# A change to a kernel

A Trainium2 kernel in Tile. Each change is traced through the code before it is run; then its result is given, and at the end why.

## The inputs

From the reference program:

~~~python
D_MODEL = 1024
BATCH = 1
SEQ = 256
DEPTH = 1
CHUNK = 64
D_MIX = 2 * D_MODEL
SSD_WIDTH = D_MIX // 2
SSD_HEAD_DIM = 64
SSD_HEADS = SSD_WIDTH // SSD_HEAD_DIM
SSD_GROUPS = 2
SSD_HPG = SSD_HEADS // SSD_GROUPS
SSD_STATE = 128
SSD_CONV = 4
SSD_CONV_CH = SSD_WIDTH + 2 * SSD_GROUPS * SSD_STATE
SC_WIDTH = D_MIX - SSD_WIDTH
SC_GROUP_DIM = 64
SC_GROUPS = SC_WIDTH // SC_GROUP_DIM
SC_CONV = 3
IN_COLS = SSD_WIDTH + SSD_CONV_CH + SSD_HEADS + 3 * SC_WIDTH
N_EXPERT_GROUPS = 4
EXPERTS_PER_GROUP = 8
N_EXPERTS = N_EXPERT_GROUPS * EXPERTS_PER_GROUP
TOP_K_IN_GROUP = 2
D_FF_EXPERT = D_MODEL // 2
EXPERT_BLOCK = 128
EPS = 1e-6
D_MIX_2 = D_MODEL
D_LRU = D_MIX_2 // 2
LRU_BLOCKS = 8
LRU_BLOCK = D_LRU // LRU_BLOCKS
CONV_WIDTH = 4
LRU_C = 8.0
GLA_HEADS = 4
GLA_DV = (D_MIX_2 - D_LRU) // GLA_HEADS
GLA_DK = GLA_DV // 2
GLA_K = GLA_HEADS * GLA_DK
GLA_V = GLA_HEADS * GLA_DV
GATE_RANK = 16
GATE_TAU = 16.0
D_FF = ((8 * D_MODEL // 3 + 255) // 256) * 256
def setup_inputs(seed=0):
    out = dict(first_inputs(seed))
    for name, value in second_inputs(seed + 1).items():
        if name != "x":
            out[name + "_2"] = value
    return out
def setup_inputs(seed=0):
    import zlib
    import numpy as np
    out = dict(_drawn_inputs(seed))
    spreads = {}
    factors = {'norm1_2': 2.931,
     'lru_ba_2': 42.729,
     'lru_bi_2': 33.63,
     'gla_b_alpha_2': 8.0,
     'gla_norm_2': 6.733,
     'norm2_2': 4.272,
     'final_norm_2': 7.755,
     'conv_b_2': 4.27}
    for name, (base, spread) in spreads.items():
        noise = np.random.default_rng([zlib.crc32(name.encode()), seed]).standard_normal(out[name].shape)
        drawn = base * np.exp(spread * noise) if base else spread * noise
        out[name] = __import__('jax').numpy.asarray(drawn.astype(out[name].dtype))
    for name, factor in factors.items():
        out[name] = (out[name] * factor).astype(out[name].dtype)
    return out
~~~

## The kernel

This version passes the check below. Parts that the changes do not touch are left out, as marked.

~~~python
from collections import deque
from contextlib import ExitStack
import concourse.bass as bass
import concourse.tile as tile
from concourse import mybir
from concourse._compat import with_exitstack
F32 = mybir.dt.float32
F32R = mybir.dt.float32r
I32 = mybir.dt.int32
BF16 = mybir.dt.bfloat16
AF = mybir.ActivationFunctionType
ALU = mybir.AluOpType
AX = mybir.AxisListType
PSUM = bass.MemoryType.PSUM
D = 1024
T = 256
NE = 32
CAP = 32
EPS = 1e-6
# ... lines 20 to 35 left out
def kernel_body(ctx: ExitStack, tc: tile.TileContext, *aps, dbg=None, stage=9):
    nc = tc.nc
    A = dict(zip(_INS, aps))
    out = aps[len(_INS)]
    V, S, P, G = nc.vector, nc.scalar, nc.tensor, nc.gpsimd
# ... lines 41 to 43 left out
    const = ctx.enter_context(tc.tile_pool(name="const", bufs=1, reuse_waits="tile"))
    ring = ctx.enter_context(tc.tile_pool(name="ring", bufs=RING))
    split = ctx.enter_context(tc.tile_pool(name="split", bufs=1, reuse_waits="tile"))
    big = ctx.enter_context(tc.tile_pool(name="big", bufs=1, reuse_waits="tile"))
    ctx.enter_context(tc.manual_schedule())
    small = ctx.enter_context(tc.tile_pool(name="small", bufs=2))
    pa = ctx.enter_context(ExitStack())
    work = pa.enter_context(tc.tile_pool(name="pa", bufs=1, reuse_waits="tile"))
    x_in = A["x"].rearrange("o (a p) d -> p (o a) d", p=128)
    h = big.tile([128, 2, D], F32, name="h")
# ... lines 54 to 56 left out
    G.iota(iot, pattern=[[1, 128]], base=0, channel_multiplier=-1)
    ident = const.tile([128, 128], F32, name="ident")
    V.tensor_scalar(ident, iot, 0.0, None, op0=ALU.is_equal)
    identb = const.tile([128, 128], BF16, name="identb")
    V.tensor_scalar(identb, iot, 0.0, None, op0=ALU.is_equal)
    after = const.tile([128, 128], BF16, name="after")
    V.tensor_scalar(after, iot, 0.0, -1.0e30, op0=ALU.is_lt, op1=ALU.mult)
    strict = const.tile([128, 128], F32, name="strict")
    V.tensor_scalar(strict, iot, 0.0, None, op0=ALU.is_gt)
# ... lines 66 to 68 left out
    def gain_rows(nm, eng=None):
        t = big.tile([128, D], F32, name="gain", tag="gain", bufs=2)
        ap = A[nm]
        (eng or nc.sync).dma_start(t, bass.AP(tensor=ap.tensor, offset=ap.offset, ap=[[0, 128], [1, D]]))
# ... lines 73 to 90 left out
    c_gn = r2.add(vec("gla_norm_2"), 1)
# ... lines 92 to 97 left out
    def more_raw(pool, n):
        raws.update(i=0, pool=pool, n=n)
# ... lines 100 to 103 left out
            return ring.tile(shape, F32, name="raw", tag="raw")
# ... lines 105 to 111 left out
    def raw_rows(ap, k0, n=4):
        t = raw_tile([128, 4, D])
# ... lines 114 to 133 left out
    G.iota(wfirst, pattern=[[-1, NE]], base=NE, channel_multiplier=0, allow_small_or_imprecise_dtypes=True)
    slots = const.tile([128, 128], F32, name="slots")
    G.iota(slots, pattern=[[1, 128]], base=-FAR, channel_multiplier=0, allow_small_or_imprecise_dtypes=True)
    fold = const.tile([64, 32], F32, name="fold")
    cols1 = const.tile([128, 128], F32, name="cols1")
    cols2 = const.tile([128, 128], F32, name="cols2")
# ... lines 140 to 153 left out
    def rsqrt_of(v, y, tmp, steps=3):
        V.tensor_scalar(tmp.bitcast(I32), v.bitcast(I32), 1, None, op0=ALU.logical_shift_right)
        V.tensor_scalar(y.bitcast(I32), tmp.bitcast(I32), -1.0, MAGIC, op0=ALU.mult, op1=ALU.add)
        for _ in range(steps):
            V.scalar_tensor_tensor(tmp, y, -0.5, y, op0=ALU.mult, op1=ALU.mult)
            V.tensor_tensor(tmp, tmp, v, op=ALU.mult)
            V.scalar_tensor_tensor(y, tmp, 1.5, y, op0=ALU.add, op1=ALU.mult)
    def token_rstd(src, scratch):
# ... lines 162 to 166 left out
        V.tensor_scalar(v, ss, 1.0 / D, EPS, op0=ALU.mult, op1=ALU.add)
        y = small.tile([128, 2], F32, name="y")
        tmp = small.tile([128, 2], F32, name="tmp")
        rsqrt_of(v, y, tmp)
# ... lines 171 to 177 left out
        V.tensor_scalar(t.bitcast(I32), v.bitcast(I32), 1, None, op0=ALU.logical_shift_right)
# ... lines 179 to 185 left out
    def to_channels(src, tiles, hi, lo):
        for a, n, _ in HALF:
# ... lines 188 to 192 left out
            S.activation(hi[:, ks, ts], pt, AF.Copy)
            V.tensor_tensor(lo[:, ks, ts], pt, hi[:, ks, ts].bitcast(F32), op=ALU.subtract)
# ... lines 195 to 197 left out
    def across_mm(dg, dst, p):
        P.matmul(p, ones, dg.rearrange("p a b -> p (a b)"), start=True, stop=True)
        S.activation(dst, p, AF.Copy)
    lo_on = [V]
    def hilo(src, shape, bufs=4):
        hi = split.tile([128, 1024], F32R, name="hi", tag="hi", bufs=bufs)
        lo = split.tile([128, 1024], F32R, name="lo", tag="lo", bufs=bufs)
        n = shape[0] * shape[1]
        hv = hi[:, :n].rearrange("p (a b) -> p a b", a=shape[0])
        lv = lo[:, :n].rearrange("p (a b) -> p a b", a=shape[0])
        S.activation(hv, src, AF.Copy)
        lo_on[0].tensor_tensor(lv, src, hv.bitcast(F32), op=ALU.subtract)
# ... lines 210 to 216 left out
    def at(i, f, *args):
        due.setdefault(i, []).append((f, args))
    def later(n, f, *args):
        at(cur[0] + n, f, *args)
    pre = {}
    def at_pre(i, f, *args):
        pre.setdefault(i, []).append((f, args))
    def later_pre(n, f, *args):
        at_pre(cur[0] + n, f, *args)
    def run_units(units, ahead=2, ready=(), pool=lambda i: False):
        n = len(units)
        ready = list(ready)
        while len(ready) < min(ahead, n):
            ready.append(units[len(ready)][0]())
        prev = None
        for i in range(n):
            cur[0] = i
            lo_on[0] = G if pool(i + ahead) else V
            if len(ready) <= i + ahead < n:
                ready.append(units[i + ahead][0]())
            for f, args in pre.pop(i, []):
                f(*args)
            res = units[i][1](ready[i])
            ready[i] = None
            if prev:
                prev()
            for f, args in due.pop(i, []):
                f(*args)
            prev = (lambda f=units[i][2], r=res: f(r)) if units[i][2] else None
        lo_on[0] = V
        cur[0] = n
        if prev:
            prev()
        while due or pre:
            cur[0] = min([*due, *pre])
            for f, args in pre.pop(cur[0], []) + due.pop(cur[0], []):
                f(*args)
# ... lines 254 to 258 left out
        S.activation(u, u, AF.Exp, scale=-1.0)
        for f in log1p_steps(u, dst):
            f()
    def conv_taps(dst, o, w, n):
        S.activation(dst, o, AF.Copy, scale=w(n - 1))
# ... lines 264 to 266 left out
    wg, wu, wd = A["w_gate"][0], A["w_up"][0], A["w_down"][0]
    EW = {}
    eloads = deque((e, m) for e in range(NE) for m in "gud")
    def load_expert():
        if eloads:
            e, m = eloads.popleft()
            if m == "d":
                EW[e, m] = raw_rows(wd[e], 0)
            else:
                t = raw_tile([128, 8, 512])
                nc.sync.dma_start(t, (wg if m == "g" else wu)[e].rearrange("(k p) c -> p k c", p=128))
                EW[e, m] = t
            if not eloads:
                more_raw(None, 0)
        elif skip:
            skip.pop()
        else:
            load_next2()
# ... lines 285 to 291 stand in the diff
            loads2.append((("fo", c // 2), 0))
    loads2.append((("fo", 5), 0))
    def load_next2():
        if loads2:
            nm, c0 = loads2.popleft()
            if nm[0] == "wo":
                R2[nm] = raw_rows(wo2, 4 * nm[1])
            elif nm[0] == "fo":
                R2[nm] = raw_rows(wfo, 4 * nm[1], min(4, NF - 4 * nm[1]))
            elif nm[0] == "fi":
                t = R2[nm] = raw_tile([128, 8, 2, 256])
                for i in range(2):
                    c0 = i * 128 * NF + nm[1] * 256
                    nc.sync.dma_start(t[:, :, i, :], wfi[:, c0:c0 + 256].rearrange("(k p) c -> p k c", p=128))
            else:
                R2[nm] = raw_cols("w_in_2", c0)
    def piece_split(e, j):
        return hilo(EW[e, "g" if j < 4 else "u"][:, 2 * (j % 4):2 * (j % 4) + 2, :], (2, 512))
    wo = A["w_out"][0]
# ... lines 311 to 317 left out
    pend = deque([("bc", 2048), ("xs0", 1024), ("xs1", 1536),
                  ("c0", 3600), ("v0", 4624), ("b0", 2576), ("c1", 4112), ("v1", 5136), ("b1", 3088),
                  ("z0", 0), ("z1", 512), (2, None), (3, None), (0, None), (1, None)])
    def load_next():
        if pend:
            nm, c0 = pend.popleft()
            R[nm] = raw_cols("w_in", c0, 4 if nm == "bc" else 1) if c0 is not None else raw_rows(wo, 4 * nm)
# ... lines 325 to 328 left out
    with ExitStack() as pp:
        psp = pp.enter_context(tc.tile_pool(name="psA0", bufs=1, space=PSUM, reuse_waits="tile"))
        xn = work.tile([128, 2, D], F32, name="xn", tag="xdt")
        norm_rows(xn, h, gmix)
        to_channels([xn[:, a, :] for a in range(2)], lambda a, n: psp.tile([128, 4, 128], F32, name="tp", tag="tp", bufs=4), hnh, hnl)
    ps = psum_a.enter_context(tc.tile_pool(name="psA", bufs=1, space=PSUM, reuse_waits="tile"))
    sums = ps.tile([64, T], F32, name="sums")
    def col_unit(src, c0, after, m=128):
        def sp():
            return hilo(src()[:, :, c0:c0 + m], (8, m))
        def mm(w):
            o = ps.tile([128, T], F32, name="mm", tag="mm", bufs=3)
            for k in range(8):
                mm3(o[:m], w[0][:, k, :], w[1][:, k, :], hnh[:, k, :], hnl[:, k, :], k == 0, k == 7)
            return o
        return sp, mm, after
# ... lines 345 to 355 left out
    def turned(dst_shape, rows):
        n = rows.shape[0]
        pt = ps.tile(dst_shape, F32, name="tp", tag="tp")
# ... lines 359 to 361 left out
    def turned_back(tok, n):
        pt = ps.tile([16, T], F32, name="tp", tag="tp")
# ... lines 364 to 368 left out
    def dt_a():
        S.activation(nega, alog, AF.Exp)
        V.tensor_copy(ts32[0], turned([128, 2, 16], dtx))
        later(1, dt_b)
    def dt_b():
        softplus_parts(ts32[0], ts32[1], ts32[2])
        later(1, dt_c)
    def dt_c():
# ... lines 377 to 379 left out
        later(1, dt_d)
    def dt_d():
# ... lines 382 to 385 left out
        later(1, dt_e)
    def dt_e():
        S.activation(ach[0:16, :], ac, AF.Copy)
        V.tensor_tensor(ach[32:48, :], ac, ach[0:16, :].bitcast(F32), op=ALU.subtract)
# ... lines 390 to 393 left out
    def turn_rows(rows, cols, r0, n):
        tr = ps.tile([128, 128], F32, name="tp", tag="tp")
        P.transpose(tr[:, :n], rows[r0:r0 + n, :], ident[r0:r0 + n, r0:r0 + n])
        V.tensor_copy(cols[:, r0:r0 + n], tr[:, :n])
    def after_xbc(dst, t):
        def f(o):
            acc = work.tile([128, T], F32, name="cacc", bufs=2)
            conv_taps(acc, o, lambda j: cols1[:, c_cw + 12 * j + t:c_cw + 12 * j + t + 1], 4)
            later(1, lambda: S.activation(dst, acc, AF.Silu, bias=cols1[:, c_cb + t:c_cb + t + 1]))
            if t == 11 or t in (3, 7):
                load_next()
        return f
    cb = work.tile([128, 2, 384], F32, name="cb")
    def do_cb(g):
        p = ps.tile([128, 384], F32, name="tp", tag="tp")
        P.matmul(p[:, 0:256], bc[:, g, 0:128], bc[:, 2 + g, :], start=True, stop=True)
        P.matmul(p[:, 256:384], bc[:, g, 128:256], bc[:, 2 + g, 128:256], start=True, stop=True)
        S.activation(cb[:, g, :], p, AF.Copy)
    xdt = {}
    def do_xdt(j):
        if j == 0:
            xdt["t"] = work.tile([128, 2, D], F32, name="xdt", tag="xdt")
        p = ps.tile([128, 2, 128], F32, name="tp", tag="tp")
# ... lines 417 to 423 left out
    def do_decay(j):
        e = work.tile([128, 2, 384], F32, name="ed", bufs=3)
        for i in range(2):
            hd = 2 * j + i
            p = ps.tile([128, 384], F32, name="acb", tag="acb", bufs=2)
            sl = sel[:, hd:hd + 1].to_broadcast([64, 128])
# ... lines 430 to 433 left out
            for b, r in enumerate((2, 4, 3)):
                s = slice(b * 128, (b + 1) * 128)
                S.activation(e[:, i, s], p[:, s], AF.Exp, bias=tmaj[:, r, hd:hd + 1])
# ... lines 437 to 447 left out
    def do_ysq(j):
# ... lines 449 to 455 left out
        later(1, sm)
    def after_z(j):
        def f(o):
            z = work.tile([128, T], F32, name="cacc", bufs=2)
            S.activation(z, o, AF.Silu)
            V.tensor_tensor(xs[:, j, :], xs[:, j, :], z, op=ALU.mult)
            later(1, do_ysq, j)
            if j % 4 == 3:
                load_next()
        return f
    sst = {}
    def rows_rstd(src, n, c, key):
        v = work.tile([16, T], F32, name="rr" + key)
        sst[key] = v
        S.activation(v[:n], src, AF.Copy, scale=1.0 / c)
        def mid():
            V.tensor_scalar(ts32[0][:, :, :n], turned([128, 2, 16], v[:n])[:, :, :n], EPS, None, op0=ALU.add)
            rsqrt_of(ts32[0][:, :, :n], ts32[1][:, :, :n], ts32[2][:, :, :n])
        def end():
            S.activation(v[:n], turned_back(ts32[1], n)[:n], AF.Copy)
        later(1, mid)
        later(2, end)
    def do_ssd_scale(g):
        p = ps.tile([128, T], F32, name="tp", tag="tp")
# ... lines 480 to 483 left out
    def make_selb():
        sst["selb"] = selb = work.tile([16, D], F32, name="selb", tag="bc")
        G.tensor_copy(selb.rearrange("p (h c) -> p h c", h=16),
# ... lines 487 to 496 left out
    def after_c(j):
        def f(o):
            if j % 4 == 0:
                scc["t"] = work.tile([128, 4, T], F32, name="scc", tag="scc")
            S.activation(scc["t"][:, j % 4, :], o, AF.Copy)
            if j % 4 == 3:
                load_next()
        return f
    def after_v(j):
        def f(o):
            u = scc["t"][:, j % 4, :]
            V.tensor_tensor(u, u, o, op=ALU.mult)
            later(1, conv_taps, sc[:, j, :], u,
                  lambda i: cols1[:, c_scw + 8 * i + j:c_scw + 8 * i + j + 1], 3)
            if j % 4 == 3:
                load_next()
        return f
    def after_b(j):
        def f(o):
            V.tensor_tensor(sc[:, j, :], sc[:, j, :], o, op=ALU.mult)
            later(1, do_scsq, j)
            if j % 4 == 3:
                load_next()
        return f
    def do_scsq(j):
# ... lines 522 to 527 left out
        later(1, sm)
# ... lines 529 to 531 left out
    units = [col_unit(src("bc"), t * 128, after_xbc(bc[:, t, :], 8 + t)) for t in range(4)]
    units.append(col_unit(lambda: wdt, 0, after_dt, m=16))
    units += [col_unit(src(f"xs{t // 4}"), (t % 4) * 128, after_xbc(xs[:, t, :], t)) for t in range(8)]
    for hf in range(2):
        for nm, mk in (("c", after_c), ("v", after_v), ("b", after_b)):
            units += [col_unit(src(f"{nm}{hf}"), i * 128, mk(hf * 4 + i)) for i in range(4)]
    units += [col_unit(src(f"z{j // 4}"), (j % 4) * 128, after_z(j)) for j in range(8)]
# ... lines 539 to 561 left out
    def split_rows(m, g):
        if g == 0:
            yhi[m] = work.tile([128, 8, T], F32R, name="yhi", tag=("hnh", "xdt")[m])
            if m == 0:
                lo = work.tile([128, 8, T], F32R, name="ylo", tag="hnl")
# ... lines 567 to 573 left out
    def row_unit(k, i):
        def sp():
            return hilo(R[k // 4][:, k % 4:k % 4 + 1, :], (1, D))
        def mm(w):
# ... lines 578 to 618 left out
        G.tensor_tensor(gains[2], gains[2], gains[1], op=ALU.mult)
# ... lines 620 to 627 left out
    mx = mx_stack.enter_context(tc.tile_pool(name="mx", bufs=1, reuse_waits="tile"))
# ... lines 629 to 636 left out
    L = ps.tile([128, 2, 36], F32, name="L", tag="acb", bufs=2)
# ... lines 638 to 643 left out
            pt = ps.tile([128, 4, 128], F32, name="tp", tag=("mm", "tp", "mm", "yp")[2 * a + n], bufs=(3, 1, 3, 1)[2 * a + n])
# ... lines 645 to 694 left out
    og, o1, o2 = t1(4, "og"), t1(NE, "o1"), t1(NE, "o2")
    el, At = t1(NE, "el"), t1(NE, "At")
    gl = L[:, :, 0:4]
# ... lines 698 to 731 left out
        V.tensor_scalar(g1, d, 1.0, None, op0=ALU.add)
        V.tensor_tensor(g1, g1, gw, op=ALU.mult)
        V.reciprocal(g1, g1)
        V.tensor_tensor(g2, g1, d, op=ALU.mult)
# ... lines 736 to 740 left out
    with ExitStack() as pp:
# ... lines 742 to 767 left out
        V.tensor_tensor(ex, gl, bcl(mg, 4), op=ALU.subtract)
        V.tensor_tensor(d, m2, m1, op=ALU.subtract)
        HS = {}
        def gather(g, hf):
            if g == 0:
                p = ps.tile([128, 4, 128], F32, name="gp", tag="mm", bufs=3)
# ... lines 774 to 785 left out
            S.activation(xv[:, :, :, 0:32], src, AF.Copy)
            V.tensor_tensor(xv[:, :, :, 32:64], src, xv[:, :, :, 0:32].bitcast(F32), op=ALU.subtract)
        P1, PY = {}, {}
        def piece(e, j):
            x0 = 64 * (e % 4)
            def mm(w):
# ... lines 792 to 800 left out
            return (lambda: piece_split(e, j)), mm, None
        def evac(e, i):
            t = mx.tile([64, 512], F32, name=f"p1s{i}")
            S.activation(t, P1[e, i], AF.Copy)
            P1[e, i] = t
        def turn(e):
# ... lines 807 to 811 left out
            sg = mx.tile([128, 4, 32], F32, name="sg", bufs=1)
            S.activation(sg, p[:, :, 0:32], AF.Silu)
            HS[e] = mx.tile([128, 4, 32], F32, name="hs", bufs=1)
            V.tensor_tensor(HS[e], sg, p[:, :, 32:64], op=ALU.mult)
# ... lines 816 to 825 left out
        def y_out(g):
            yh = split.tile([128, D], F32R, name="hi", tag="hi", bufs=4)
            yl = split.tile([128, D], F32R, name="lo", tag="lo", bufs=4)
            gs = CT[g][1]
            for n in range(2):
                ns = slice(n * 512, (n + 1) * 512)
                S.activation(yh[:, ns], PY[g][n], AF.Copy, scale=gs)
                V.scalar_tensor_tensor(yl[:, ns], PY[g][n], gs, yh[:, ns].bitcast(F32), op0=ALU.mult, op1=ALU.subtract)
            ysb[g] = yh, yl
        def combine(g, a, after=None):
# ... lines 836 to 843 left out
        def overflow():
            mr_stack.close()
            over = nc.values_load(cmax[0:1, 0:1], min_val=0, max_val=T)
            with tc.If(over > CAP), ExitStack() as ov:
                op_ = ov.enter_context(tc.tile_pool(name="ov", bufs=1))
                ow = ov.enter_context(tc.tile_pool(name="ow", bufs=2))
                def block(e, base):
# ... lines 851 to 870 left out
                    for nm, w in (("og", wg), ("ou", wu)):
# ... lines 872 to 880 left out
                    sg = op_.tile([128, 512], F32, name="osg")
                    S.activation(sg, pgu[0], AF.Silu)
                    V.tensor_tensor(sg, sg, pgu[1], op=ALU.mult)
                    p = ps.tile([128, 4, 128], F32, name="gp", tag="gp")
                    for f in range(4):
                        P.transpose(p[:, f, :], sg[:, f * 128:(f + 1) * 128], ident)
                    ht = op_.tile([128, 4, 128], F32, name="oht")
                    V.tensor_copy(ht, p)
                    y = op_.tile([128, D], F32, name="oy")
# ... lines 890 to 914 left out
        X2, early2 = {}, []
        def pools2():
            hn = ctx.enter_context(tc.tile_pool(name="hn", bufs=1, side="right", reuse_waits="tile"))
            X2["pool"] = ExitStack()
            xc = X2["pool"].enter_context(tc.tile_pool(name="xc", bufs=1, side="right", reuse_waits="tile"))
            X2["hi"], X2["lo"] = [hn.tile([128, 8, T], F32R, name=f"hn{i}") for i in "hl"]
            X2["g"], X2["x"] = [xc.tile([128, 2, D], F32, name=n) for n in ("g2", "xn2")]
            X2["sh"], X2["sg"] = [small.tile([128, 2, 2], F32, name=f"s{i}") for i in "hg"]
        def start2(a, n, ns):
            (V if a else G).tensor_tensor(X2["x"][:, a, ns], h[:, a, ns], gains[2][:, ns], op=ALU.mult)
            if not a:
                S.activation(X2["g"][:, a, ns], h[:, a, ns], AF.Square, accum_out=X2["sh"][:, a, n:n + 1])
        def split2(n):
            for _ in range(n):
                early2.append(hilo(*([(wz2, (8, 16))] + [(R2["kq"][:, :, 256 + j * 128:384 + j * 128], (8, 128))
                                                         for j in range(2)])[len(early2)]))
# ... lines 931 to 933 left out
        ps = pp.enter_context(tc.tile_pool(name="psE", bufs=1, space=PSUM, reuse_waits="tile"))
# ... lines 935 to 944 left out
        for e in range(NE):
            b = 8 * (e + 1)
            at(b - 4, evac, e, 0)
            at(b, evac, e, 1)
# ... lines 949 to 960 left out
        run_units([piece(e, j) for e in range(NE) for j in range(8)], ready=early)
        split2(1)
        to_channels([X2["x"][:, a, :] for a in range(2)], lambda a, n: ps.tile([128, 4, 128], F32, name="tp", tag=("p1", "p1", "p2", "gp")[2 * a + n],
                                                  bufs=(2, 2, 1, 1)[2 * a + n]), X2["hi"], X2["lo"])
        g2 = X2["g"]
        for a, n, ns in HALF:
            if a:
                S.activation(g2[:, a, ns], h[:, a, ns], AF.Square, accum_out=X2["sh"][:, a, n:n + 1])
        for a, n, ns in HALF:
            G.tensor_tensor(g2[:, a, ns], h[:, a, ns], gains[1][:, ns], op=ALU.mult)
            S.activation(X2["x"][:, a, ns], g2[:, a, ns], AF.Square, accum_out=X2["sg"][:, a, n:n + 1])
# ... lines 972 to 974 left out
    if stage == 2:
        X2["pool"].close()
        return
    with ExitStack() as pc:
        hnh, hnl = X2["hi"], X2["lo"]
        gains += [gain_rows("norm2_2", nc.gpsimd), gain_rows("final_norm_2", nc.gpsimd)]
        mix = ExitStack()
        mw = mix.enter_context(tc.tile_pool(name="mw", bufs=1, reuse_waits="tile"))
        rsb = mw.tile([128, T], F32, name="rsb")
        v1, v2, y1, y2, t2 = [small.tile([128, 2], F32, name=f"w{i}") for i in range(5)]
        dg = mw.tile([128, 2, 128], F32, name="dg", tag="sq2", bufs=2)
        def scales2():
            V.tensor_tensor(v1, X2["sh"][:, :, 0], X2["sh"][:, :, 1], op=ALU.add)
            V.tensor_tensor(v2, X2["sg"][:, :, 0], X2["sg"][:, :, 1], op=ALU.add)
            V.tensor_scalar(v1, v1, 1.0 / D, EPS, op0=ALU.mult, op1=ALU.add)
            V.tensor_scalar(t2, v1, EPS, None, op0=ALU.mult)
            V.scalar_tensor_tensor(v2, v2, 1.0 / D, t2, op0=ALU.mult, op1=ALU.add)
            rstd_chain(v2, y2, t2)
            across(y2, dg)
        def rows2_():
            rstd_chain(v1, y1, t2)
            for a in range(2):
                V.tensor_scalar(h[:, a, :], X2["g"][:, a, :], y1[:, a:a + 1], None, op0=ALU.mult)
            dump("x2", h)
        psm = ExitStack()
        ps = psm.enter_context(tc.tile_pool(name="psC", bufs=1, space=PSUM, reuse_waits="tile"))
        def buf(name, tag=None, dt=F32):
            return mw.tile([128, 4, T], dt, name=name, tag=tag or name)
        wab = [mw.tile([128, 4, 128], F32, name=f"wab{i}", tag=f"wab{i}") for i in range(2)]
        for t, src_ in zip(wab, (wa2, wi2)):
            G.memset(t, 0.0)
            for s in range(2):
                r = slice(s * 64, (s + 1) * 64)
                G.tensor_copy(t[r, :, r], src_[r])
        diag = mw.tile([128, 128], F32, name="diag")
        G.memset(diag, 0.0)
        for s in range(2):
            G.memset(diag[s * 64:(s + 1) * 64, s * 64:(s + 1) * 64], 1.0)
        cmask = mw.tile([128, T], F32, name="cmask")
        G.memset(cmask, 1.0)
        G.memset(cmask.rearrange("p (c t) -> p c t", c=4)[:, :, 0:1], 0.0)
# ... lines 1016 to 1025 stand in the diff
            def f(o):
                def w(j):
                    return cols2[:, c_cw2 + 4 * j + t:c_cw2 + 4 * j + t + 1]
                a = xf[:, t, :]
                x = rg[:, t, :]
                V.tensor_tensor(x, o, rsb, op=ALU.mult)
                def first():
                    S.activation(a, x, AF.Identity, scale=w(3), bias=cols2[:, c_cb2 + t:c_cb2 + t + 1])
                def rest():
                    for j in (2, 1, 0):
                        s = 3 - j
# ... lines 1037 to 1051 stand in the diff
            G.tensor_tensor(ix[:, t, :], ix[:, t, :], xf[:, t, :], op=ALU.mult)
        def lru_exp():
# ... lines 1054 to 1080 stand in the diff
        eb = mw.tile([128, 2, 4], F32, name="eb")
        c4 = "p j (c t) -> p j c t"
# ... lines 1083 to 1103 stand in the diff
                V.tensor_tensor_scan(zu[:, j, :], cmask, zb[:, j, :], 0.0, op0=ALU.mult, op1=ALU.add)
            bv = zu.rearrange(c4, c=4)
            be = bv[:, :, :, 63:64]
            V.tensor_tensor(za.rearrange(c4, c=4), be.to_broadcast([128, 2, 4, 64]), bv, op=ALU.subtract)
            later(1, lambda: [S.activation(za, za, AF.Exp, scale=1.0 / 16),
                              S.activation(eb.unsqueeze(3), be, AF.Exp, scale=1.0 / 16)])
            later(2, kq_decay)
        def kq_decay():
            V.tensor_tensor(kd, kd, za, op=ALU.mult)
            V.tensor_tensor(qd.rearrange(c4, c=4), qs.rearrange(c4, c=4),
                            eb.unsqueeze(3).to_broadcast([128, 2, 4, 64]), op=ALU.mult)
        def after_k(j):
            return lambda o: V.tensor_tensor(kd[:, j, :], o, rsb, op=ALU.mult)
        def after_q(j):
            def f(o):
                V.scalar_tensor_tensor(qs[:, j, :], o, 0.125, rsb, op0=ALU.mult, op1=ALU.mult)
                if j == 1:
                    load_next2()
            return f
        def k_turn():
            p = ps.tile([128, 2, 256], F32, name="tp", tag="tp")
            for a in range(2):
# ... lines 1126 to 1132 stand in the diff
            def mm(w):
                if i == 0:
                    Z["v"] = [ps.tile([128, 512], F32, name="op", tag="op", bufs=2) for _ in range(2)]
                for a in range(2):
                    ts = slice(a * 128, (a + 1) * 128)
                    for kk in range(2):
                        k = 2 * i + kk
                        P.matmul(Z["v"][a], hnh[:, k, ts], w[0][:, kk, :], start=(k == 0), stop=False)
                        P.matmul(Z["v"][a], hnh[:, k, ts], w[1][:, kk, :], start=False, stop=False)
                        P.matmul(Z["v"][a], hnl[:, k, ts], w[0][:, kk, :], start=False, stop=(k == 7))
            def af(_):
                for a in range(2):
                    S.activation(vt[:, a, :], Z["v"][a], AF.Copy, scale=y2[:, a:a + 1])
                load_next2()
# ... lines 1147 to 1155 stand in the diff
                         vt[r, c // 2, hd * 128:(hd + 1) * 128], start=True, stop=True)
            def fin():
                if c == 0:
                    V.tensor_copy(st[1], p)
                else:
# ... lines 1161 to 1186 stand in the diff
            r = slice((hd % 2) * 64, (hd % 2) * 64 + 64)
            j = hd // 2
            p = ps.tile([128, T], F32, name="op", tag="op", bufs=2)
            for a in range(2):
                P.matmul(p[:, a * 128:(a + 1) * 128], vt[:, a, hd * 128:(hd + 1) * 128], sT[a][:, hd, :],
                         start=(a == 0), stop=False)
            for c in range(1, 4):
                P.matmul(p[:, c * 64:(c + 1) * 64], st[c][r, j, :], qd[r, j, c * 64:(c + 1) * 64],
                         start=False, stop=(c == 3))
            sq = mw.tile([128, T], F32, name="sq2", bufs=2)
            def evac():
                S.activation(sq, p, AF.Square)
                V.tensor_scalar(Z["og"][:, hd, :], p, cols2[:, c_gn:c_gn + 1], None, op0=ALU.mult)
            def sums_():
# ... lines 1201 to 1208 stand in the diff
            S.activation(Z["nv"], Z["ss"], AF.Copy, scale=1.0 / 128)
        def gla_norm1():
# ... lines 1211 to 1234 stand in the diff
            if k == 0:
                for i, (a, n, _) in enumerate(HALF):
                    po[a, n] = ps.tile([128, 512], F32, name="po", tag=tags[i], bufs=3 if tags[i] == "mm" else 2)
            for a in range(2):
                ts = slice(a * 128, (a + 1) * 128)
                for n in range(2):
                    ns = slice(n * 512, (n + 1) * 512)
# ... lines 1242 to 1251 stand in the diff
        def src2(nm):
            return lambda: R2[nm]
# ... lines 1254 to 1284 stand in the diff
        at(4, more_bufs)
# ... lines 1286 to 1293 stand in the diff
        to_channels(x3, lambda a, n: ps.tile([128, 4, 128], F32, name="tp", tag=("tp", "tq", "ss", "mm")[2 * a + n],
                                             bufs=(1, 1, 1, 3)[2 * a + n]), hnh, hnl)
        psm.close()
        mix.close()
        dump("x3", h)
        late = pc.enter_context(tc.tile_pool(name="late", bufs=1, reuse_waits="tile"))
        xn = late.tile([128, 2, D], F32, name="xn3")
        rsb = late.tile([128, T], F32, name="rsb3")
        dg = late.tile([128, 2, 128], F32, name="dg3")
        junk = late.tile([128, 512], F32, name="junk")
        def squares():
            for a, n, ns in HALF:
                S.activation(junk, h[:, a, ns], AF.Square, accum_out=X2["sh"][:, a, n:n + 1])
        def mean_rstd():
            V.tensor_tensor(v1, X2["sh"][:, :, 0], X2["sh"][:, :, 1], op=ALU.add)
            V.tensor_scalar(v1, v1, 1.0 / D, EPS, op0=ALU.mult, op1=ALU.add)
            rstd_chain(v1, y1, t2)
        squares()
        with ExitStack() as pp:
            ps = pp.enter_context(tc.tile_pool(name="psF", bufs=1, space=PSUM, reuse_waits="tile"))
            sgf, actf = {}, {}
            def gate_unit(f):
                def after(o):
                    t = sgf[f] = late.tile([128, T], F32, name="sgf", bufs=3)
                    V.tensor_tensor(t, o, rsb, op=ALU.mult)
                    def silu():
                        S.activation(t, t, AF.Silu)
                        G.tensor_tensor(t, t, rsb, op=ALU.mult)
                    later(1, silu)
                return col_unit(lambda: R2["fi", f // 2][:, :, 0, :], (f % 2) * 128,
                                after if f else lambda o: later(1, after, o))
            def up_unit(f):
                def after(o):
                    later(1, gated, o)
                    if f % 2 == 1:
                        load_next2()
                def gated(o):
                    t = sgf.pop(f)
                    V.tensor_tensor(t, t, o, op=ALU.mult)
                    later(1, act_split, f, t)
                return col_unit(lambda: R2["fi", f // 2][:, :, 1, :], (f % 2) * 128,
                                after if f else lambda o: later(1, after, o))
            def act_split(f, t):
                hi = late.tile([128, T], F32R, name="ah", bufs=5)
                lo = late.tile([128, T], F32R, name="al", bufs=5)
                S.activation(hi, t, AF.Copy)
                V.tensor_tensor(lo, t, hi.bitcast(F32), op=ALU.subtract)
                actf[f] = hi, lo
            def out_unit(f):
                def mm(w):
                    rows_mm(f, NF, *actf.pop(f), w, ("po", "po", "pp", "pp"))
                    if f % 4 == 3:
                        load_next2()
                return (lambda: hilo(R2["fo", f // 4][:, f % 4:f % 4 + 1, :], (1, D))), mm, None
            units = []
            for f in range(NF):
                units += [gate_unit(f), up_unit(f)]
                if f >= 3:
                    units.append(out_unit(f - 3))
            units += [out_unit(NF - 3), out_unit(NF - 2), out_unit(NF - 1)]
            at(0, lambda: [mean_rstd(), across(y1, dg)])
            at_pre(2, lambda: across_mm(dg, rsb, ps.tile([128, T], F32, name="rsp", tag="rsp")))
            run_units(units, ready=early3)
            for a, n, ns in HALF:
                V.tensor_tensor(h[:, a, ns], h[:, a, ns], po[a, n], op=ALU.add)
                G.tensor_tensor(xn[:, a, ns], h[:, a, ns], gains[4][:, ns], op=ALU.mult)
# ... lines 1360 to 1362 left out
        for a, n, ns in HALF:
            if n == 0:
                S.activation(xn[:, a, ns], xn[:, a, ns], AF.Copy, scale=y1[:, a:a + 1])
# ... lines 1366 to 1374 left out
def kernel(**inputs):
# ... lines 1376 to 1382 left out
    for name in _INS:
        a = _np.ascontiguousarray(inputs[name])
        arrays[f"in_{name}_dram"] = a
        args.append(nc.dram_tensor(f"in_{name}_dram", a.shape, _mybir.dt.from_np(a.dtype), kind="ExternalInput").ap())
    for i, (shape, dtype) in enumerate(_OUTS):
        dt = _mybir.dt.from_np(_np.dtype(dtype))
        args.append(nc.dram_tensor(f"out_{i}_dram", shape, dt, kind="ExternalOutput").ap())
# ... lines 1390 to 1393 left out
~~~

## The check

Each version is built for the chip and then run in the instruction-level simulator with its race detector on. The run must end, and the outputs must be finite and agree with the reference within bounds. A version can fail by a data race, a semaphore race, a deadlock, NaN or inf, wrong values, a read of memory that it has not written, or a refusal by the build. The simulator fills memory that was never written with NaN and refuses most reads of bytes that still belong to an earlier tile. Tile gives a tile its slot at its first write; tiles of one tag take their slots in the order in which the code first writes them, while other ready work may be reordered; a deadlock over slots is found when the kernel is built. The race detector takes semaphore waits and drains, with what follows from them, as order. Queue order serves between TensorE's matmuls and transposes, except in the row-tile case below; on another engine it does not order a compute instruction's write after an earlier compute instruction's read, whatever the distance. It also counts as data races, when nothing orders them, two engines on one PSUM bank and 32-partition quadrant, reads included; two matmuls from different row tiles of one tiling mode into one bank and quadrant; and two Pool instructions in which different Q7 cores both read or both write the same 16 partitions, the cores being counted from each operand's start partition. A wait on an engine's compute instruction covers its earlier compute instructions. Most reads of SBUF or PSUM bytes last written under another tensor's name are refused, padding included.

## Change 1, to the kernel above

~~~diff
--- before.py
+++ after.py
@@ -285,7 +285,7 @@
     wo2, wfi, wfo = A["w_out_2"][0], A["w_ffn_in_2"][0], A["w_ffn_out_2"][0]
     skip = [0, 0]
     R2 = {}
-    loads2 = deque([("kq", 1024), ("lx", 0), ("v", 1536), ("lg", 512), ("g", 2048), (("wo", 0), 0), (("wo", 1), 0)])
+    loads2 = deque([("kq", 1024), ("v", 1536), ("lx", 0), ("g", 2048), ("lg", 512), (("wo", 1), 0), (("wo", 0), 0)])
     for c in range(11):
         loads2.append((("fi", c), 0))
         if c % 2 == 1:
@@ -1016,10 +1016,10 @@
         xf, rg, ix = [buf(n) for n in ("xf", "rg", "ix")]
         al = s2 = gl = vt = None
         def more_bufs():
-            nonlocal al, s2, gl, vt
+            nonlocal al, s2, vt
             X2["pool"].close()
             mw2 = mix.enter_context(tc.tile_pool(name="mw2", bufs=1, side="right", reuse_waits="tile"))
-            al, s2, gl, vt = [mw2.tile([128, 4, T], F32, name=n, tag=n) for n in ("al", "s2", "gl", "vt")]
+            al, s2, vt = [mw2.tile([128, 4, T], F32, name=n, tag=n) for n in ("al", "s2", "vt")]
             vt = vt.rearrange("p (a c) t -> p a (c t)", a=2)
             X2["mw2"] = mw2
         def after_lx(t):
@@ -1037,15 +1037,15 @@
                         V.scalar_tensor_tensor(a[:, s:], x[:, :T - s], w(j), a[:, s:], op0=ALU.mult, op1=ALU.add)
                 later(1, first)
                 later(1, rest)
-                later(2, gate_mm, t)
+                later_pre(3, gate_mm, t)
                 if t == 3:
                     load_next2()
             return f
         def gate_mm(t):
-            p = ps.tile([128, 2, T], F32, name="tp", tag=("tp", "tq")[t % 2])
+            p = ps.tile([128, 2, T], F32, name="tp", tag="tq")
             for i in range(2):
                 P.matmul(p[:, i, :], wab[i][:, t, :], xf[:, t, :], start=True, stop=True)
-            later(1, gate_act, t, p)
+            later(0, gate_act, t, p)
         def gate_act(t, p):
             for i, (dst, c) in enumerate(((rg, c_ba), (ix, c_bi))):
                 S.activation(dst[:, t, :], p[:, i, :], AF.Sigmoid, bias=cols2[:, c + t:c + t + 1])
@@ -1054,27 +1054,32 @@
             for t in range(4):
                 S.activation(al[:, t, :], rg[:, t, :], AF.Exp, scale=sp8[:, 4 + t:5 + t])
                 S.activation(rg[:, t, :], rg[:, t, :], AF.Tanh, scale=sp8[:, t:t + 1])
-        def lru_sqrt():
-            V.tensor_tensor(s2, al, al, op=ALU.mult)
+            G.tensor_tensor(s2, al, al, op=ALU.mult)
+        def lru_q():
             V.scalar_tensor_tensor(s2, s2, 1.0, rg, op0=ALU.add, op1=ALU.mult)
+        def lru_u():
             S.activation(s2, s2, AF.Sqrt)
-        def lru_u():
             G.tensor_tensor(s2, s2, ix, op=ALU.mult)
         def lru_scan(t):
             V.tensor_tensor_scan(rg[:, t, :], al[:, t, :], s2[:, t, :], 0.0, op0=ALU.mult, op1=ALU.add)
         act = {}
         def after_lg(t):
             def f(o):
+                nonlocal gl
+                if t == 0:
+                    gl = X2["mw2"].tile([128, 4, T], F32, name="gl", tag="gl")
                 V.tensor_tensor(gl[:, t, :], o, rsb, op=ALU.mult)
-                later(1, lambda: S.activation(gl[:, t, :], gl[:, t, :], AF.Gelu_apprx_tanh))
                 if t == 3:
                     load_next2()
             return f
+        def lru_gelu():
+            S.activation(gl, gl, AF.Gelu_apprx_tanh)
         def lru_out(t):
             if t == 0:
                 act["lh"], act["ll"] = [X2["mw2"].tile([128, 4, T], F32R, name="l" + n, tag=n) for n in ("al", "s2")]
             V.tensor_tensor(gl[:, t, :], gl[:, t, :], rg[:, t, :], op=ALU.mult)
             S.activation(act["lh"][:, t, :], gl[:, t, :], AF.Copy)
+        def lru_lo(t):
             V.tensor_tensor(act["ll"][:, t, :], gl[:, t, :], act["lh"][:, t, :].bitcast(F32), op=ALU.subtract)
         zs = mw.tile([16, T], F32, name="zs", tag="zs")
         zb, zu, za, kd, qs, qd = [mw.tile([128, 2, T], F32, name=n, tag=n) for n in ("zb", "zu", "za", "kd", "qs", "qd")]
@@ -1083,21 +1088,21 @@
         Z = {}
         def after_z(o):
             later(1, lambda: V.tensor_tensor(zs, o[:16], rsb[:16], op=ALU.mult))
-            later(2, zf)
+            later_pre(2, zf)
         def zf():
             Z["p"] = p = ps.tile([128, 2, T], F32, name="tp", tag="tp")
             for j in range(2):
                 P.matmul(p[:, j, :], wal[:, j * 128:(j + 1) * 128], zs, start=True, stop=True)
-            later(1, zexp)
+            later(0, zexp)
         def zexp():
             for j in range(2):
                 V.tensor_scalar(zb[:, j, :], Z["p"][:, j, :], cols2[:, c_gb + j:c_gb + j + 1], None, op0=ALU.add)
             S.activation(zu, zb, AF.Abs)
             S.activation(zu, zu, AF.Exp, scale=-1.0)
             poly = log1p_steps(zu, za)
-            for i in range(3):
-                later(1 + i, lambda fs=poly[4 * i:4 * i + 4]: [f() for f in fs])
-            later(4, la)
+            for i, (b, e) in enumerate(((0, 3), (3, 6), (6, 8), (8, 10))):
+                later(1 + i, lambda fs=poly[b:e]: [f() for f in fs])
+            later(5, la)
         def la():
             V.scalar_tensor_tensor(zb, zb, 0.0, za, op0=ALU.min, op1=ALU.subtract)
             for j in range(2):
@@ -1126,7 +1131,7 @@
                 for j in range(2):
                     P.transpose(p[:, a, j * 128:(j + 1) * 128], kd[:, j, a * 128:(a + 1) * 128], ident)
             Z["kdt"] = mw.tile([128, 2, T], F32, name="kdt", tag="zb")
-            later(1, V.tensor_copy, Z["kdt"], p)
+            later(0, V.tensor_copy, Z["kdt"], p)
         def v_unit(i):
             def sp():
                 return hilo(R2["v"][:, 2 * i:2 * i + 2, :], (2, 512))
@@ -1147,9 +1152,9 @@
             return sp, mm, af if i == 3 else None
         st = [None] + [mw.tile([128, 2, 128], F32, name=f"st{c}") for c in range(1, 4)]
         sT = {}
-        def update(c, tag):
+        def update(c):
             r = slice((c % 2) * 64, (c % 2) * 64 + 64)
-            p = ps.tile([128, 2, 128], F32, name="tp", tag=tag)
+            p = ps.tile([128, 2, 128], F32, name="tp", tag="tp")
             for hd in range(4):
                 o0 = (hd % 2) * 64
                 P.matmul(p[o0:o0 + 64, hd // 2, :], Z["kdt"][r, c // 2, hd * 64:(hd + 1) * 64],
@@ -1161,26 +1166,34 @@
                     for j in range(2):
                         V.scalar_tensor_tensor(st[c + 1][:, j, :], st[c][:, j, :], eb[:, j, c:c + 1], p[:, j, :],
                                                op0=ALU.mult, op1=ALU.add)
-            later(1, fin)
+            later(0, fin)
         def scores(a):
-            sT[a] = mw.tile([128, 4, 128], F32, name="sT", tag=f"wab{a}")
+            if a == 0:
+                t = X2["mw2"].tile([128, 8, 128], F32, name="sT", tag="gl")
+                sT.update({i: t[:, 4 * i:4 * i + 4, :] for i in range(2)})
             ts = slice(a * 128, (a + 1) * 128)
             for s in range(2):
                 p = ps.tile([128, 2, 128], F32, name="sc", tag=("tq", "ss")[s])
                 r = slice(s * 64, s * 64 + 64)
                 for j in range(2):
                     P.matmul(p[:, j, :], kd[r, j, ts], qs[r, j, ts], start=True, stop=True)
-                later(1, lambda p=p, s=s: V.tensor_tensor(sT[a][:, s::2, :], p,
+                later(0, lambda p=p, s=s: V.tensor_tensor(sT[a][:, s::2, :], p,
                                                           diag[:, None, :].to_broadcast([128, 2, 128]), op=ALU.mult))
         def after_g(hd):
             def f(o):
-                if hd == 0:
-                    Z["sg"] = buf("sg", "ix")
-                V.tensor_tensor(Z["sg"][:, hd, :], o, rsb, op=ALU.mult)
-                later(1, lambda: S.activation(Z["sg"][:, hd, :], Z["sg"][:, hd, :], AF.Silu))
+                if hd % 2 == 0:
+                    Z["sg", hd // 2] = mw.tile([128, 2, T], F32, name="sg", tag=("zu", "za")[hd // 2])
+                V.tensor_tensor(Z["sg", hd // 2][:, hd % 2, :], o, rsb, op=ALU.mult)
                 if hd == 3:
                     load_next2()
             return f
+        def g_silu():
+            for i in range(2):
+                S.activation(Z["sg", i], Z["sg", i], AF.Silu)
+        def og_gate():
+            for i in range(2):
+                o = Z["og"][:, 2 * i:2 * i + 2, :]
+                G.tensor_tensor(o, o, Z["sg", i], op=ALU.mult)
         def attend(hd):
             if hd == 0:
                 Z["og"] = buf("og", "xf")
@@ -1201,8 +1214,8 @@
                 if hd == 0:
                     Z["ss"] = ps.tile([4, T], F32, name="ss", tag="ss")
                 P.matmul(Z["ss"], col4[:, 3 - hd:7 - hd], sq, start=(hd == 0), stop=(hd == 3))
-            later(1, evac)
-            later(2, sums_)
+            later(0, evac)
+            later_pre(1, sums_)
         n3 = [mw.tile([128, 2, 4], F32, name=f"n{i}") for i in range(3)]
         def gla_norm0():
             Z["nv"] = mw.tile([4, T], F32, name="nv", tag="zs")
@@ -1211,24 +1224,28 @@
             p = ps.tile([128, 2, 4], F32, name="tp", tag="tp")
             for b in range(2):
                 P.transpose(p[:, b, :], Z["nv"][:, b * 128:(b + 1) * 128], ident[:4, :4])
-            V.tensor_scalar(n3[0], p, EPS, None, op0=ALU.add)
-            rsqrt_of(*n3)
+            def fin():
+                V.tensor_scalar(n3[0], p, EPS, None, op0=ALU.add)
+                rsqrt_of(*n3)
+            later(0, fin)
         def gla_norm2():
             p = ps.tile([4, T], F32, name="tp", tag="tp")
             for b in range(2):
                 P.transpose(p[:, b * 128:(b + 1) * 128], n3[1][:, b, :], ident)
-            S.activation(Z["nv"], p, AF.Copy)
+            later(0, lambda: S.activation(Z["nv"], p, AF.Copy))
         def gla_scale(i):
-            p = ps.tile([128, 2, T], F32, name="bn", tag=("tp", "tq")[i])
+            Z["bn", i] = p = ps.tile([128, 2, T], F32, name="bn", tag=("tp", "tq")[i])
             for n in range(2):
                 hd = 2 * i + n
                 P.matmul(p[:, n, :], ident[:4, hd:hd + 1].to_broadcast([4, 128]), Z["nv"], start=True, stop=True)
+        def gla_split(i):
             o = Z["og"][:, 2 * i:2 * i + 2, :]
-            V.tensor_tensor(o, o, p, op=ALU.mult)
-        def gla_split():
-            act["gh"], act["gl"] = buf("gh", "rg", F32R), buf("gl_", "ix", F32R)
-            S.activation(act["gh"], Z["og"], AF.Copy)
-            V.tensor_tensor(act["gl"], Z["og"], act["gh"].bitcast(F32), op=ALU.subtract)
+            V.tensor_tensor(o, o, Z["bn", i], op=ALU.mult)
+            hi = mw.tile([128, 2, T], F32R, name="gh", tag=("wab0", "wab1")[i])
+            lo = mw.tile([128, 2, T], F32R, name="gl_", tag=("kd", "qs")[i])
+            S.activation(hi, o, AF.Copy)
+            V.tensor_tensor(lo, o, hi.bitcast(F32), op=ALU.subtract)
+            act[i] = hi, lo
         po = {}
         def rows_mm(k, n_k, a_hi, a_lo, w, tags=None):
             wh, wl = w
@@ -1242,10 +1259,14 @@
                     P.matmul(po[a, n], a_hi[:, ts], wh[:, 0, ns], start=(k == 0), stop=False)
                     P.matmul(po[a, n], a_hi[:, ts], wl[:, 0, ns], start=False, stop=False)
                     P.matmul(po[a, n], a_lo[:, ts], wh[:, 0, ns], start=False, stop=(k == n_k - 1))
-        def row_unit2(k):
+        def row_unit2(i):
+            k = (i + 4) % 8
             def mm(w):
-                hi, lo = (act["lh"], act["ll"]) if k < 4 else (act["gh"], act["gl"])
-                rows_mm(k, 8, hi[:, k % 4, :], lo[:, k % 4, :], w, ("op", "op", "mm", "mm"))
+                if k < 4:
+                    hi, lo = [act[n][:, k, :] for n in ("lh", "ll")]
+                else:
+                    hi, lo = [t[:, k % 2, :] for t in act[k // 2 - 2]]
+                rows_mm(i, 8, hi, lo, w, ("op", "op", "mm", "mm"))
                 if k % 4 == 3:
                     load_next2()
             return (lambda: hilo(R2["wo", k // 4][:, k % 4:k % 4 + 1, :], (1, D))), mm, None
@@ -1254,31 +1275,34 @@
         units = [col_unit(lambda: wz2, 0, after_z, m=16)]
         units += [col_unit(src2("kq"), 256 + j * 128, after_k(j)) for j in range(2)]
         units += [col_unit(src2("kq"), j * 128, after_q(j)) for j in range(2)]
+        units += [v_unit(i) for i in range(4)]
         units += [col_unit(src2("lx"), t * 128, after_lx(t)) for t in range(4)]
-        units += [v_unit(i) for i in range(4)]
+        units += [col_unit(src2("g"), t * 128, after_g(t)) for t in range(4)]
         units += [col_unit(src2("lg"), t * 128, after_lg(t)) for t in range(4)]
-        units += [col_unit(src2("g"), t * 128, after_g(t)) for t in range(4)]
-        units += [row_unit2(k) for k in range(8)]
-        at(11, k_turn)
-        at(13, lru_exp)
-        at(12, scores, 0)
-        at(14, lru_sqrt)
-        at(13, scores, 1)
-        at(15, lru_u)
-        at(14, update, 0, "tp")
-        at(14, update, 1, "tq")
-        at(15, update, 2, "tp")
+        units += [row_unit2(i) for i in range(8)]
+        at_pre(11, k_turn)
+        at_pre(11, scores, 0)
+        at_pre(12, scores, 1)
+        for c in range(3):
+            at_pre(12 + c, update, c)
+        for hd in range(4):
+            at_pre(15 + hd // 2, attend, hd)
+        at(17, gla_norm0)
+        at_pre(18, gla_norm1)
+        at_pre(19, gla_norm2)
+        at(18, g_silu)
+        at(19, og_gate)
+        for i in range(2):
+            at_pre(20, gla_scale, i)
+            at(20, gla_split, i)
+        at(17, lru_exp)
+        at(18, lru_q)
+        at(19, lru_u)
         for t in range(4):
-            at(16 + t // 2, lru_scan, t)
-            at(18 + t, lru_out, t)
-            at(17 + t // 2, attend, t)
-        at(23, lambda: G.tensor_tensor(Z["og"], Z["og"], Z["sg"], op=ALU.mult))
-        at(21, gla_norm0)
-        at(22, gla_norm1)
-        at(23, gla_norm2)
-        at(24, gla_scale, 0)
-        at(24, gla_scale, 1)
-        at(24, gla_split)
+            at(20 + t // 2, lru_scan, t)
+            at(23, lru_out, t)
+            at(24, lru_lo, t)
+        at(22, lru_gelu)
         at(0, scales2)
         at_pre(2, lambda: across_mm(dg, rsb, ps.tile([128, T], F32, name="rsp", tag="tq")))
         at(3, rows2_)
@@ -1286,8 +1310,8 @@
         early3 = []
         for j in range(2):
             at(len(units) - 2 + j, lambda j=j: early3.append(hilo(R2["fi", 0][:, :, j, 0:128], (8, 128))))
-        run_units(units, ready=early2, pool=lambda i: i in (6, 8, 10, 12))
-        x3 = [X2["mw2"].tile([128, D], F32, name="x3", tag=n) for n in ("al", "s2")]
+        run_units(units, ready=early2, pool=lambda i: i in (6, 8, 10, 12, 14, 16))
+        x3 = [X2["mw2"].tile([128, D], F32, name="x3", tag=n) for n in ("gl", "vt")]
         for a, n, ns in HALF:
             V.tensor_tensor(h[:, a, ns], h[:, a, ns], po[a, n], op=ALU.add)
             (V if a else G).tensor_tensor(x3[a][:, ns], h[:, a, ns], gains[3][:, ns], op=ALU.mult)
~~~

### Trace

1. Inventory of the hunks, in order.
- `loads2`: v before lx, g before lg, wo1 before wo0. This is the ring order.
- `more_bufs`: only al, s2 and vt come from mw2. gl is made later.
- `after_lx`/`gate_mm`: `later_pre(3, gate_mm, t)`, always tag "tq", `gate_act` by `later(0)`.
- LRU: the s2 product moves to G, with new `lru_q`, `lru_gelu` and `lru_lo`.
- z path: `zf` by `later_pre(2)`, `zexp` by `later(0)`, the polynomial cut in four, `la` at +5.
- `k_turn`, `update`: evacuation by `later(0)`. `update` always uses tag "tp".
- `scores`: sT becomes one [128,8,128] tile on tag "gl" of mw2. sg becomes two [128,2,T] tiles on "zu" and "za".
- `attend`: `evac` by `later(0)`, `sums_` by `later_pre(1)`. og stays on tag "xf".
- GLA norm and split: new tiles on "wab0", "wab1", "kd" and "qs".
- `row_unit2` runs k = 4..7, then 0..3.
- The unit list and the times are new. x3 sits on "gl" and "vt".

2. Unit numbers: z 0, k 1-2, q 3-4, v 5-8, lx 9-12, g 13-16, lg 17-20, rows 21-28. In iteration i, `run_units` emits the split of i+2, then `pre[i]`, the matmuls of i, the after-function of i-1, and `due[i]`.

3. Question: can a `later(0)` be lost? `due.pop(i, [])` is taken once, so a `later(0)` called from a due function would land in a list that only the final loop drains. The callers are `zf`, `gate_mm`, `k_turn`, `update`, `scores`, `attend`, `gla_norm1` and `gla_norm2`. Each is entered through `at_pre` or `later_pre`, before `due.pop`. None is lost.

4. Loads. Consumption is kq, v, lx, g, lg, wo1, wo0. The new `loads2` has that order, and `row_unit2(0)` has k = 4, reading `R2["wo", 1]`. The order matches.

5. z path. The after-function of unit 0 runs in iteration 1. `zs` is written in due 2, `zf` is in pre 3, `zexp` in due 3, polynomial pieces in due 4-7, `la` in due 8. The slices (0,3), (3,6), (6,8), (8,10) cover ten steps. The earlier slices could hold up to twelve, and the list length depends on `log1p_steps`, whose lines are left out. `kq_decay` falls at 10 and `k_turn` at pre 11, so kd and qd are ready in code order.

6. "zb", "zu", "za". kdt on "zb" is first written in due 11. The last printed reader of zb is in `la` (8). sg on "zu" is first written in iteration 14 and on "za" in iteration 16. Their last old readers are at 9 and 10. These turnovers close.

7. "gl" in mw2. sT is first written in due 11 and last read by `attend(3)` in pre 16. gl is first written by `after_lg(0)` in iteration 18, after that read. sT is 8*128*4 = 4096 bytes per partition, and so is gl. vt is written by unit 8's after-function in iteration 9 and read from pre 15. `more_bufs` at 4 precedes both.

8. lx path, by hand. Unit 9+t has its after-function in iteration 10+t, where `cur[0]` is 10+t. `first` and `rest` are in due 11+t. `later_pre(3, gate_mm, t)` lands in pre 13+t, so t = 0 gives 13, t = 2 gives 15 and t = 3 gives 16. `gate_mm` reads `xf[:, t, :]` as the moving operand. `gate_act` in due 13+t ends with `G.tensor_tensor(ix[:, t, :], ix[:, t, :], xf[:, t, :], op=ALU.mult)`. The last reads of xf are therefore in pre 16 (TensorE) and due 16 (Pool).

9. Who takes the xf slot next? `attend` has `if hd == 0: Z["og"] = buf("og", "xf")`. Pool mw has bufs=1, so og takes xf's only slot. `at_pre(15 + hd // 2, attend, hd)` puts hd 0 and 1 in pre 15. `evac`, by `later(0)`, writes `Z["og"][:, hd, :]` on VectorE in due 15. That is og's first write, one iteration before the last xf reads.

10. Could the write merely wait while later work frees xf? The release of xf needs all its accessors, `gate_mm(3)` and `gate_act(3)` among them. List order of pre 16: `attend(2)` and `attend(3)` were registered before the run, `gate_mm(3)` was appended in iteration 13, and `sums_` in iteration 15. TensorE therefore has `attend(2)` ahead of `gate_mm(3)`.

11. `attend(2)` allocates `tag="op", bufs=2`. Both slots hold the p of hd 0 and 1. Each p is read by `S.activation(sq, p, AF.Square)` and by the VectorE `tensor_scalar` that writes og. The cycle is: the og write waits for xf's release, which waits for `gate_mm(3)`. That matmul stands behind `attend(2)` on TensorE, which waits for an "op" slot, which is held until the og write reads p. The kernel has entered `tc.manual_schedule()`, so the written order is the one to follow.

12. Does some reordering escape it? If `gate_mm(3)` moved ahead of `attend(2)`, its inputs would be ready (`rest` in due 14) and tq would free after `gate_act(2)`. A free scheduler could then finish. Under the written order the cycle stands. In the version before, lx was units 5-8, so the last gate work was at 12, and `attend` began at 17.

13. Remaining places, briefly. "op" also served the v accumulators, read in iteration 9, well before 15. "tq" carries sc in pre 11-12 and gates in 13-16, each evacuated in its own iteration. "wab0/1" is last read in pre 16, and gh is written in due 20. kd and qs are last read in pre 12, and lo is written in due 20. Sums for hd 0-1 are in pre 16 and hd 2-3 in pre 17, with `gla_norm0` in due 17. `lru_lo` in due 24 precedes row unit 25, where k = 0. The G operands al, s2, og and sg are all in SBUF, which suits an engine that cannot access PSUM.

14. Weighing. One fault stands out: og claims xf's single slot in iteration 15 while xf is still needed in iteration 16, and the two "op" slots close the circle. It is met in slot allocation, before any value is computed. The forecast is a deadlock found by the build. The doubt left is whether the builder reorders `gate_mm(3)` forward.

Verdict before the run: it deadlocks (chance of passing: 6 in 100).

### Result

The version deadlocked.

~~~text
DeadlockException: Deadlock detected!
Tile og_7087 (needed by I-7132, InstTensorScalarPtr from kernel.py::1212) is waiting for a slot of tag 'xf' of pool 'mw' (bufs=1); all of that tag's slots are held by xf_6525.
Tile raw_7398 (needed by I-7399, InstDMACopy from kernel.py::114) is waiting for a slot of tag 'raw' (without tag= or offset=, a tile's tag is its name) of pool 'ring' (bufs=5); all of that tag's slots are held by raw_6418, raw_6759, raw_6851, raw_7023, raw_7228.
Tile op_7142 (needed by I-7143, InstMatmult from kernel.py::1204) is waiting for a slot of tag 'op' (without tag= or offset=, a tile's tag is its name) of pool 'psC' (bufs=2); all of that tag's slots are held by op_7088, op_7095.
If the tiles on a line above must be live at the same time, raise bufs= for their tag or give some of them another tag.
  line 1414, in kernel: with _tile.TileContext(nc) as tc:
~~~

## Trying a fix

Steps 9 to 11 found this: og_7087 waits for the tag 'xf' slot held by xf_6525, and op_7142 for an 'op' slot held by op_7088 or op_7095. The repair must place `gate_mm(3)` before `attend(2)` on TensorE.

~~~diff
--- before.py
+++ after.py
@@ -1038,5 +1038,5 @@
                 later(1, first)
                 later(1, rest)
-                later_pre(3, gate_mm, t)
+                later_pre(2, gate_mm, t)
                 if t == 3:
                     load_next2()
~~~

The gates now run in iterations 12 to 15, each after its `rest`. `gate_mm(3)` is in pre 15, ahead of `attend(2)`, and its activations and Pool product need nothing from og, so xf frees. In pre 12 `gate_mm(0)` follows `scores(1)` on "tq"; the VectorE evacuation it awaits needs no later matmul. The main doubts are the polynomial's ten steps, whose lines are left out, and a fault hidden behind the deadlock. Chance of passing: 83 in 100.

The patched version passed the check.

The pass confirms that the deadlock is gone and that no second fault stood behind it in the check; the patched version was not run on a chip. The patch cures the fault. It gives up one iteration between `rest` and `gate_mm`, and in iteration 12 two tiles share "tq", so TensorE waits there for an evacuation. "must place `gate_mm(3)` before `attend(2)`" is too strong: freeing the og write from xf's slot would also break the cycle.

## Why change 1 failed

The rule comes from the code and the message: a one-slot tag is freed only after its tile's last access, so under `tc.manual_schedule()` a later tile's first write must not hold up anything that stands, in an engine's written order, ahead of the old tile's last reader.

The build stops while the instructions are being ordered, so no program exists and nothing reaches a chip.

The trace in hindsight. The cause reached is the real one, and steps 8 to 11 decided it; the recount gives the same numbers.

One detail of step 7 is false: vt is not first read in pre 15, since `update(0)` in pre 12 already reads `vt[r, c // 2, ...]`. The write in iteration 9 still precedes it, so the forecast does not change.

Step 12's doubt, whether the builder would move `gate_mm(3)` forward, is settled: it did not. Its remark that a free scheduler could finish was not run. Step 5 rested on the left-out `log1p_steps`; the patched version keeps the same four slices and passes. The trace did not foresee the `raw` line of the message; the patch leaves the ring and its loads as they were and passes, so that wait followed from the same stall.

To carry over. When units are reordered and a tile reuses a one-slot tag, compute the iteration of the old tile's last access, later callbacks included, and of the new tile's first write. If the write comes first, check whether the last old reader stands behind, in its engine's written order, that write itself or an instruction that waits for it, directly or through others, as `attend(2)` does here through an "op" slot.
